# A change to a kernel

A Trainium2 kernel in raw Bass. Each change is traced through the code before it is run; then its result is given, and at the end why.

## The inputs

From the reference program:

~~~python
D_MODEL = 1024
BATCH = 1
SEQ = 128
DEPTH = 2
DEC_BATCH = 1
DEC_SEQ = 512
PAST_LEN = 128
GRID_W = 64
N_MIXERS = 4
DEEPNORM_ALPHA = (2.0 * DEPTH) ** 0.25
DEEPNORM_BETA = (8.0 * DEPTH) ** -0.25
ADA_CHUNKS = 6
NORM_EPS = 1e-5
M_HEADS = 4
M_DK = 128
M_DV = 256
M_CHUNK = 64
M_FGATE_BIAS = 3.0
G_HEADS = 4
G_DK = 128
G_DV = 256
G_GATE_RANK = 16
G_GATE_NORM = 16.0
G_CHUNK = 32
NA_HEADS = 16
NA_HD = 64
NA_ROWS = 8
NA_COLS = 16
NA_BAND = 2 * NA_COLS
NA_NCB = GRID_W // NA_COLS
MLA_HEADS = 16
MLA_Q_LORA = 512
MLA_KV_LORA = 256
MLA_NOPE = 64
MLA_ROPE = 32
MLA_VD = 64
ROPE_BASE = 10000.0
Q_BLOCK = 128
PEER_HEADS = 8
PEER_NKEYS = 128
PEER_EXPERTS = PEER_NKEYS * PEER_NKEYS
PEER_KDIM = 256
PEER_HALF = PEER_KDIM // 2
PEER_TOPK = 16
PEER_TBLOCK = 128
kernel_name = 'hybrid_diffusion_trunk_step'
~~~

The reference program's inputs, by name, type and shape:

~~~text
x_prompt: float32 [1, 128, 1024]
x_sample: float32 [1, 512, 1024]
c: float32 [1, 1024]
c_ctx: float32 [1024]
state_mlstm_C: float32 [1, 2, 4, 128, 256]
state_mlstm_n: float32 [1, 2, 4, 128]
state_mlstm_m: float32 [1, 2, 4]
state_gla_S: float32 [1, 2, 4, 128, 256]
cache_na_k: float32 [1, 128, 16, 64]
cache_na_v: float32 [1, 128, 16, 64]
cache_mla_ckv: float32 [1, 128, 256]
cache_mla_kpe: float32 [1, 128, 32]
ada_w: float32 [2, 1024, 6144]
ada_b: float32 [2, 6144]
ln_mix_g: float32 [2, 1024]
ln_mix_b: float32 [2, 1024]
ln_ffn_g: float32 [2, 1024]
ln_ffn_b: float32 [2, 1024]
mlstm_w_in: float32 [1024, 3088]
mlstm_b_gate: float32 [16]
mlstm_norm_w: float32 [1024]
mlstm_w_out: float32 [1024, 1024]
gla_w_in: float32 [1024, 3104]
gla_w_gate2: float32 [2, 16, 512]
gla_b_gate2: float32 [2, 512]
gla_norm_w: float32 [256]
gla_w_out: float32 [1024, 1024]
na_w_in: float32 [1024, 3072]
na_rpb: float32 [16, 15, 31]
na_w_out: float32 [1024, 1024]
mla_w_in: float32 [1024, 800]
mla_q_norm: float32 [512]
mla_w_qup: float32 [512, 1536]
mla_kv_norm: float32 [256]
mla_w_kvup: float32 [256, 2048]
mla_w_out: float32 [1024, 1024]
peer_w_q: float32 [2, 1024, 2048]
peer_subkeys: float32 [2, 8, 2, 128, 128]
peer_u: float32 [2, 16384, 1024]
peer_v: float32 [2, 16384, 1024]
~~~

## The kernel

This version passes the check below. Parts that the changes do not touch are left out, as marked.

~~~python
from contextlib import ExitStack
import numpy as np
import concourse.bass as bass
from concourse import mybir
F32 = mybir.dt.float32
U32 = mybir.dt.uint32
ALU = mybir.AluOpType
ACT = mybir.ActivationFunctionType
AX = mybir.AxisListType
P = 128
D = 1024
KD = D // P
HALF = 512
SEQ, DEC_SEQ = 128, 512
NT = (SEQ + DEC_SEQ) // P
# ... lines 16 to 19 left out
NH, DK, DV = 4, 128, 256
# ... lines 21 to 24 left out
EH, TOPK, NKEYS = 8, 16, 128
# ... lines 26 to 43 left out
    at, where = 0, {}
# ... lines 45 to 50 left out
def allocate(nc, ctx, const_cols):
    m = Mem()
    def sb(name, shape, dt=F32):
        return ctx.enter_context(nc.sbuf_tensor(name, shape, dt))
    m.X = sb("X", [P, NT, D])
    m.mod = sb("mod", [P, 3, 2, D])
    m.lnw = sb("lnw", [P, 2, D])
    m.cst = sb("cst", [P, const_cols])
    m.big = sb("big", [P, 2 * RING * D])
    m.wrk = sb("wrk", [P, 14336])
    m.W = m.wrk[:, 0:8192].rearrange("p (s k n) -> p s k n", s=2, k=KD)
    m.hT = m.wrk[:, 8192:13312].rearrange("p (t k n) -> p t k n", t=NT, k=KD)
    m.H = m.wrk[:, 8192:13312].rearrange("p (t n) -> p t n", t=NT)
    m.y = sb("y", [P, D])
    m.yT = sb("yT", [P, KD, P])
# ... lines 66 to 73 left out
    m.ps = ctx.enter_context(nc.psum_tensor("ps", [P, 8, HALF], F32))
# ... lines 75 to 77 left out
class Stage:
    def __init__(self, nc, name):
        self.nc, self.name, self.sems, self.ctx = nc, name, [], ExitStack()
    def sem(self, name):
        self.sems.append(self.nc.alloc_semaphore(f"{self.name}_{name}"))
        return self.sems[-1]
# ... lines 84 to 92 left out
FIRST = 2 * D // HALF
# ... lines 94 to 102 left out
        w_full = [st.sem(f"w_full{g}") for g in range(FIRST)]
        ps_full, row_done, c_loaded, c_step, stored, stream_in, cleared, bias_in, next_in = (
            st.sem(n) for n in ("ps_full", "row_done", "c_loaded", "c_step", "stored", "stream_in", "cleared",
                                "bias_in", "next_in"))
        slot = [m.big[:, g * KD * HALF:(g + 1) * KD * HALF].rearrange("p (k n) -> p k n", k=KD) for g in range(FIRST)]
        rows = m.scr[:, 0:FIRST * P]
# ... lines 109 to 163 left out
def project_and_rows(nc, m, a):
# ... lines 165 to 167 left out
    flat = lambda x: x.rearrange("p a n -> p (a n)")
# ... lines 169 to 171 left out
    KV, KH, SLOTS = 6, 3, 3
# ... lines 173 to 182 left out
    def at(parts, j):
        for x, first, n in parts:
            if first <= j < first + n:
                return x[:, (j - first) * P:(j - first + 1) * P]
    def spans(parts):
        for x, first, n in parts:
            layer, g = tasks[first]
            yield x, layer, slice(g * HALF, (g + n) * HALF)
    after_unit = lambda j: -(-(320 + 87 * j) // 69)
    with Stage(nc, "proj0") as st:
        w_full = [st.sem("w_full0"), st.sem("w_full1")]
        rows_in = [st.sem("rows_in_prompt"), st.sem("rows_in_latents")]
# ... lines 195 to 203 left out
        def _(sp):
            for c in range(2):
                for n in (1, 0):
                    row = a["rows"][0, c, n * D:(n + 1) * D]
                    sp.dma_start(m.mod[:, n, c, :], row.partition_broadcast(P)).then_inc(rows_in[c], 16)
            sp.dma_start(wg, w[:, :, NP_:NP_ + G]).then_inc(wg_full, 16)
            def load_rows_of(j):
                layer, g = tasks[j]
# ... lines 212 to 240 left out
        def _(dve):
# ... lines 242 to 255 left out
            def accumulate(j):
                if j >= 2:
                    dve.wait_ge(row_full, j - 1)
                for k in range(KV):
# ... lines 260 to 262 left out
                    for c in range(2):
                        part, weight = slot[i % SLOTS][:, k % KH, :], m.silu_c[:, k, c:c + 1]
                        if k == 0:
                            ins = dve.tensor_scalar(acc[j % 2][c], part, weight, None, ALU.mult)
                        else:
                            dve.wait_ge(acc_done, (j * KV + k - 1) * 2 + c + 1)
                            ins = dve.scalar_tensor_tensor(out=acc[j % 2][c], in0=part, scalar=weight, in1=acc[j % 2][c],
# ... lines 270 to 286 left out
        def _(pe):
            def transpose(t):
                pe.wait_ge(modulated, t * 2 + 2)
                if t > 0:
                    pe.wait_ge(copied, t)
                for k in range(KD):
                    tr = pe.transpose(m.ps[:, 5 + k // 4, (k % 4) * P:(k % 4 + 1) * P], m.y[:, k * P:(k + 1) * P],
                                      m.ident)
                tr.then_inc(transposed, 1)
# ... lines 296 to 329 left out
            done = 0
# ... lines 331 to 345 left out
        def _(act):
            def copy(t):
                act.wait_ge(transposed, t + 1)
                act.copy(flat(m.hT[:, t]), flat(m.ps[:, 5:7, :])).then_inc(copied, 1)
# ... lines 350 to 363 left out
    m.ident = view("ident")
# ... lines 365 to 379 left out
        self.sem, self.steps = sem, steps.split()
    def at(self, i, step):
        return i * len(self.steps) + self.steps.index(step) + 1
# ... lines 383 to 388 left out
def mlstm_scan(nc, m, a):
    FW, BW = 0, 1
    base = [m.wrk[:, 0:8192], m.mod[:].rearrange("p a c n -> p (a c n)")]
    at = [0]
# ... lines 393 to 415 left out
    with Stage(nc, "mlstm") as st:
# ... lines 417 to 478 left out
                    act.wait_ge(dve_[d].sem, dve_[d].at(i, "shifted"))
# ... lines 480 to 493 left out
        def _(pe):
# ... lines 495 to 498 left out
            def rows(i):
# ... lines 500 to 502 left out
            def round_(i, at_end=False):
                first = is_first(i)
                tiles = tiles_of(pe, i)
                for d in range(2):
# ... lines 507 to 511 left out
                    for n in range(2):
                        for h in range(NH):
                            tr = pe.transpose(bank(d, n)[:, h * P:(h + 1) * P],
# ... lines 515 to 526 left out
                for d in range(2):
                    pe.wait_ge(dve_[d].sem, dve_[d].at(i, "S"))
                    for h in range(NH):
                        tr = pe.transpose(bank(d, 0)[:, h * P:(h + 1) * P], E[d][:, h * P:(h + 1) * P], m.ident)
                    tr.then_inc(pe_[d].sem, 1)
                    for h in range(NH):
                        tr = pe.transpose(bank(d, 1)[:, h * P:(h + 1) * P], qs[d][:, h * P:(h + 1) * P], m.ident)
# ... lines 534 to 569 left out
        def _(dve):
# ... lines 571 to 590 left out
            def round_(i, at_end=False):
                first = is_first(i)
                tiles = tiles_of(dve, i)
# ... lines 594 to 596 left out
                    dve.wait_ge(ahead_pe[d].sem, ahead_pe[d].at(i, "rows"))
# ... lines 598 to 687 left out
NORM = "st0 st1 mv eps rstd centred gained"
def layer_norm(nc, dve, m, order, act_order, i, y, out, ready, passed, rows=None):
    stats, mv, rs = m.stat[:, 0:12], m.stat[:, 12:14], m.stat[:, 14:15]
    own = lambda step: dve.wait_ge(order.sem, order.at(i, step))
    rows = m.lnw if rows is None else rows
# ... lines 693 to 709 left out
def layer_norm_sqrt(act, m, order, act_order, i):
    act.wait_ge(order.sem, order.at(i, "eps"))
    act.activation(m.stat[:, 14:15], m.stat[:, 14:15], ACT.Sqrt).then_inc(act_order.sem, 1)
def mixer_output(nc, m, a, layer):
    w = a[("mlstm_w_out", "gla_w_out")[layer]].rearrange("(k p) n -> p k n", p=P)
    norm_w = a[("mlstm_norm_w", "gla_norm_w")[layer]]
    W = m.wrk[:, 0:KD * D].rearrange("p (k n) -> p k n", k=KD)
# ... lines 717 to 721 left out
    with Stage(nc, f"out{layer}") as st:
# ... lines 723 to 726 left out
        passed, norm_loaded, next_in = (st.sem(n) for n in ("passed", "norm_loaded", "next_in"))
# ... lines 728 to 730 left out
        def _(sp):
# ... lines 732 to 737 left out
            for n in (1, 0):
                for c in range(2):
                    row = a["rows"][layer, c, (3 + n) * D:(4 + n) * D]
# ... lines 741 to 748 left out
        def _(pe):
            def tile(t):
                first = is_first(t)
                pe.wait_ge(head.sem, head.at(t, "gated"))
                if not first:
                    pe.wait_ge(copied, t)
                for k in range(KD):
                    tr = pe.transpose(m.ps[:, k // 4, (k % 4) * P:(k % 4 + 1) * P], m.y[:, k * P:(k + 1) * P], m.ident)
                tr.then_inc(transposed, 1)
                if not first:
                    pe.wait_ge(rest.sem, rest.at(t - 1, "scaled"))
# ... lines 760 to 790 left out
        def _(dve):
            def head_norm(t):
# ... lines 793 to 803 left out
                dve.scalar_tensor_tensor(out=var, in0=var, scalar=float(layer == 1), in1=mv[:, :, 1], op0=ALU.mult,
                                         op1=ALU.add).then_inc(head.sem, 1)
                own("ms")
                dve.tensor_scalar(var, var, EPS, None, ALU.add).then_inc(head.sem, 1)
# ... lines 808 to 812 left out
                for h in range(NH):
                    y = m.y[:, h * DV:(h + 1) * DV]
                    if layer == 0:
                        ins = dve.tensor_scalar(y, hh(h), mv[:, h, 0:1], var[:, h:h + 1], ALU.subtract, ALU.mult)
                    else:
                        ins = dve.tensor_scalar(y, hh(h), var[:, h:h + 1], None, ALU.mult)
                    ins.then_inc(head.sem, 1)
# ... lines 820 to 825 left out
            def residual(t, c):
                dve.wait_ge(product, t + 1)
                if not is_first(t):
                    dve.wait_ge(rest.sem, rest.at(t - 1, "done"))
                dve.tensor_tensor(z, m.ps[:, 2:4, :].rearrange("p b n -> p (b n)"), m.mod[:, 2, c, :],
                                  ALU.mult).then_inc(rest.sem, 1)
                dve.wait_ge(rest.sem, rest.at(t, "scaled"))
                dve.scalar_tensor_tensor(out=z, in0=m.X[:, t, :], scalar=ALPHA, in1=z, op0=ALU.mult,
                                         op1=ALU.add).then_inc(rest.sem, 1)
# ... lines 835 to 843 left out
def load_rows(sp, m, a, layer, first, which, ln, sem, rows=None):
    for n in which:
        for c in range(2):
            row = a["rows"][layer, c, (first + n) * D:(first + n + 1) * D]
            sp.dma_start(m.mod[:, n, c, :], row.partition_broadcast(P)).then_inc(sem, 16)
    for n, name in enumerate(("g", "b")):
        sp.dma_start((m.lnw if rows is None else rows)[:, n, :], a[f"ln_{ln}_{name}"][layer].partition_broadcast(P)).then_inc(sem, 16)
ROUTE = ("mx0 mx1 ix0 ix1 cut0 cut1 mxb0 mxb1 ixb0 ixb1 idxf0 idxf cand mxc ixc cutc mxd neg ixd "
         "row col rc hot picked pair expert rsum gate")
# ... lines 853 to 865 stand in the diff
    return m.route_gate[:, (ROUTED + j) * TOPK:(ROUTED + j + 1) * TOPK]
def deferred_tile(m):
    return row_of(m.big, 2)
# ... lines 869 to 891 stand in the diff
    u, v = (a[name].rearrange("l e n -> (l e) n") for name in ("peer_u", "peer_v"))
    flat = lambda x: x.rearrange("p a n -> p (a n)")
    wq, sk = query_weights(m), sub_keys(m)
    ring_u = [row_of(m.wrk, r) for r in range(RU)]
    ring_v = [m.lnw[:, 0], m.lnw[:, 1], row_of(m.big, 14), row_of(m.big, 5)] + \
# ... lines 897 to 905 stand in the diff
        at[0] += n
        return m.qk[:, at[0] - n:at[0]]
    qh = [m.qhT[:, 0], m.qhT[:, 1]]
# ... lines 909 to 919 left out
    xm_ps = flat(m.ps[:, 4:6, :])
    three = lambda ap: ap.rearrange("p (a b) -> p a b", b=TOPK)
    four = lambda ap: ap.rearrange("p (c a b) -> p c a b", c=2, b=TOPK)
    sum_bank = lambda i: 6 * (i // 2 % 2)
# ... lines 924 to 930 stand in the diff
        route_pe = Order(st.sem("route_pe"), "qh scores")
        prep = Order(st.sem("prep"), "scaled shifted")
        gelu = Order(st.sem("gelu"), "sq cubic arg half weight")
        gelu_act = Order(st.sem("gelu_act"), "tanh")
        fin = Order(st.sem("fin"), NORM + " done")
# ... lines 936 to 944 stand in the diff
        block = st.block()
        @block.sync
        def _(sp):
            load_rows(sp, m, a, layer, 3, (2,), "ffn", rows_in, ln_rows)
            for n in range(1, EH // 2):
                for e in range(2):
# ... lines 951 to 956 stand in the diff
                    sp.wait_ge(fin.sem, fin.at(k, "done"))
                    sp.dma_start(y, m.X[:, t, :]).then_inc(stored, 16)
# ... lines 959 to 979 stand in the diff
                    for k in range(KD):
                        mm = pe.matmul(m.ps[:, 2, p * P:(p + 1) * P], wq[e][:, k, p * P:(p + 1) * P], xT[t][:, k, :],
                                       start=k == 0, stop=k == KD - 1)
                mm.then_inc(route_pe.sem, 1)
            def scores(R):
                pe.wait_ge(act_qh.sem, act_qh.at(R, "qh"))
                if R >= 1:
                    pe.wait_ge(act_scores.sem, act_scores.at(R - 1, "scores"))
                for p in range(2):
                    mm = pe.matmul(m.ps[:, 3, p * P:(p + 1) * P], qh[R % 2][:, p * P:(p + 1) * P],
                                   sk[:, routes[R][0], p * NKEYS:(p + 1) * NKEYS], start=True, stop=True)
                mm.then_inc(route_pe.sem, 1)
            def sum_v(i, r):
# ... lines 993 to 997 left out
                for h in range(2):
                    mm = pe.matmul(m.ps[:, b + h, :], diag[r], ring_v[r % RV][:, h * HALF:(h + 1) * HALF],
                                   start=r == 0 and i % 2 == 0, stop=r == on_pe(i) - 1 and i % 2 == 1)
                mm.then_inc(used_v, 1)
            def group(i):
# ... lines 1003 to 1008 stand in the diff
                        scores(coming[0])
                    if r == 10 and len(coming) == 2:
                        queries(coming[1])
                    if r == 14 and len(coming) == 2:
                        scores(coming[1])
            transpose(0)
            for R in range(2):
                queries(R)
                scores(R)
# ... lines 1018 to 1020 left out
            scores(2)
            pe.wait_ge(xT_copied, NT)
            for i in range(N):
# ... lines 1024 to 1033 stand in the diff
            def copy_scores(R):
                act.wait_ge(route_pe.sem, route_pe.at(R, "scores"))
                if R >= 1:
                    act.wait_ge(route.sem, route.at(R - 1, "cut1"))
                act.copy(s, m.ps[:, 3, 0:2 * NKEYS]).then_inc(act_scores.sem, 1)
# ... lines 1039 to 1041 left out
            def show_tile(p):
                if p >= 1:
                    act.wait_ge(used_u, p * 2 * TOPK)
                act.copy(xm_ps, xm[tile(2 * p)]).then_inc(shown, 1)
            def diagonal(i):
                act.wait_ge(gelu.sem, gelu.at(i, "weight"))
                for r in range(on_pe(i)):
                    if i >= 1:
                        act.wait_ge(used_v, (i - 1) * TOPK + r + 1)
                    act.activation(diag[r], m.ident, ACT.Copy, scale=wv[i % 2][:, r:r + 1]).then_inc(diagonals, 1)
            def group(i):
# ... lines 1053 to 1055 left out
                now = period_routes[i]
                coming = period_routes[i + 1] if i + 1 < N else []
                if i % 2 == 0 and i >= 2 and last_pair[tile(i - 2)] == i // 2 - 1 and tile(i - 2) in finished:
                    layer_norm_sqrt(act, m, fin, fin_act, finished.index(tile(i - 2)))
                if len(now) == 2:
                    copy_scores(now[1])
                if coming:
                    copy_queries(coming[0])
                if now:
                    exp(now[0])
                if coming:
                    copy_scores(coming[0])
                if len(now) == 2:
                    exp(now[1])
                if len(coming) == 2:
# ... lines 1071 to 1076 stand in the diff
            act.wait_ge(prep.sem, prep.at(0, "shifted"))
            show_tile(0)
            copy_queries(1)
            copy_xT(1)
            copy_xT(2)
            exp(0)
            copy_scores(1)
            copy_xT(3)
            copy_xT(4)
            copy_queries(2)
            exp(1)
# ... lines 1088 to 1094 stand in the diff
                if i >= 1 or r >= RU:
                    pool.wait_ge(used_u, i * TOPK + r + 1 - RU)
                pool.sem_inc(gather_passed, 1)
                pool.indirect_dma_start(ring_u[r % RU], None, u, bass.IndirectOffsetOnAxis(
                    ap=expert_slot(m, slot_at[work[i]])[:, r:r + 1], axis=0)).then_inc(landed_u[r % RU], 16)
            def row_v(i, r):
                if i >= 1 or r >= RV:
                    pool.wait_ge(used_v, i * TOPK + r + 1 - RV)
                elif r == 4:
                    pool.wait_ge(prep.sem, prep.at(NT - 1, "shifted"))
                pool.sem_inc(gather_passed, 1)
                pool.indirect_dma_start(ring_v[r % RV], None, v, bass.IndirectOffsetOnAxis(
                    ap=expert_slot(m, slot_at[work[i]])[:, r:r + 1], axis=0)).then_inc(landed_v[r % RV], 16)
# ... lines 1108 to 1118 left out
            for r in range(HALF_ROWS, TOPK):
                row_v(0, r)
                row_u(1, r)
            for i in range(1, N - 1):
                routed(i + 1)
                for r in range(TOPK):
                    row_v(i, r)
# ... lines 1126 to 1145 stand in the diff
                def own(step):
                    dve.wait_ge(route.sem, route.at(R, step))
                if k == 0:
                    dve.wait_ge(act_scores.sem, act_scores.at(R, "scores"))
# ... lines 1150 to 1152 left out
                elif k == 1:
# ... lines 1154 to 1210 left out
                elif k == 12:
                    own("picked")
                    dve.tensor_reduce(three(pair), four(hot), AX.X, ALU.add).then_inc(route.sem, 1)
                    own("pair")
                    dve.scalar_tensor_tensor(out=expert_slot(m, slot), in0=half(pair, 0), scalar=float(NKEYS),
                                             in1=half(pair, 1), op0=ALU.mult, op1=ALU.add).then_inc(route.sem, 1)
# ... lines 1217 to 1221 left out
            def dot(i, r):
# ... lines 1223 to 1225 left out
                dve.wait_ge(landed_u[r % RU], (i * 2 + r // RU + 1) * 16)
                dve.scalar_tensor_tensor(out=ring_u[r % RU], in0=ring_u[r % RU], scalar=1.0, in1=xm_ps, op0=ALU.mult,
                                         op1=ALU.mult, accum_out=act_u[i % 2][:, r:r + 1]).then_inc(used_u, 1)
            def gelu_argument(i):
                own, b = lambda step: dve.wait_ge(gelu.sem, gelu.at(i, step)), i % 2
                dve.wait_ge(used_u, (i + 1) * TOPK)
                dve.tensor_tensor(t1[b], act_u[b], act_u[b], ALU.mult).then_inc(gelu.sem, 1)
                own("sq")
                dve.tensor_scalar(t1[b], t1[b], 0.044715, 1.0, ALU.mult, ALU.add).then_inc(gelu.sem, 1)
                own("cubic")
                dve.tensor_tensor(t1[b], t1[b], act_u[b], ALU.mult).then_inc(gelu.sem, 1)
            def gelu_weight(i):
                b = i % 2
                dve.wait_ge(gelu_act.sem, gelu_act.at(i, "tanh"))
                dve.scalar_tensor_tensor(out=wv[b], in0=tanh[b], scalar=1.0, in1=act_u[b], op0=ALU.add, op1=ALU.mult)\
                    .then_inc(gelu.sem, 1)
                dve.wait_ge(gelu.sem, gelu.at(i, "half"))
                dve.tensor_tensor(wv[b], wv[b], gate_slot(m, slot_at[work[i]]), ALU.mult).then_inc(gelu.sem, 1)
# ... lines 1244 to 1256 stand in the diff
                t, b = tile(2 * p), sum_bank(2 * p)
                last = p == N // 2 - 1
                dve.wait_ge(used_v, (p + 1) * 2 * TOPK - (HALF_ROWS if last else 0))
                dve.wait_ge(summed, p + NT)
                sums = flat(m.ps[:, b:b + 2, :])
                if last:
                    dve.wait_ge(tail_done, HALF_ROWS)
                    dve.tensor_tensor(tail_acc, sums, tail_acc, ALU.add).then_inc(tail_done, 1)
                    dve.wait_ge(tail_done, HALF_ROWS + 1)
                    sums = tail_acc
                dve.tensor_tensor(gated, sums, m.mod[:, 2, min(t, 1), :], ALU.mult).then_inc(gate_sums.sem, 1)
                dve.wait_ge(gate_sums.sem, gate_sums.at(p, "gated"))
                dve.tensor_tensor(m.X[:, t, :], m.X[:, t, :], gated, ALU.add).then_inc(summed, 1)
                if last_pair[t] == p and t in finished:
                    k = finished.index(t)
                    dve.wait_ge(summed, NT + p + 1)
# ... lines 1273 to 1278 stand in the diff
                if now:
                    route_piece(now[0], 0)
                gelu_weight(i)
                done = 1
                for r in range(TOPK):
                    if i + 1 < N:
# ... lines 1285 to 1296 stand in the diff
                dot(0, r)
                if r < 14:
                    route_piece(1, r)
# ... lines 1300 to 1307 stand in the diff
                period(i)
            tail_sum()
            add_sums(N // 2 - 1)
class Beside:
    def __init__(self, m, st, first, ring_u, ring_v):
        self.m, self.first, self.ring_u, self.ring_v = m, first, ring_u, ring_v
        self.landed_u = [st.sem(f"landed_u{r}") for r in range(len(ring_u))]
        self.landed_v = [st.sem(f"landed_v{r}") for r in range(len(ring_v))]
        self.used_u, self.used_v, self.gather_passed = (st.sem(n) for n in ("used_u", "used_v", "gather_passed"))
        self.gelu = Order(st.sem("gelu"), "sq cubic arg half weight")
        self.gelu_act = Order(st.sem("gelu_act"), "tanh")
        self.xm, self.acc = deferred_tile(m), m.diag[:]
        at = 2 * ROUTED * TOPK
        four = [m.route_gate[:, at + n * 2 * TOPK:at + (n + 1) * 2 * TOPK] for n in range(4)]
        self.act_u, self.tanh_u, self.wv, self.t1 = ([x[:, 0:TOPK], x[:, TOPK:2 * TOPK]] for x in four)
    def gather(self, pool, u, v):
        ru, rv = len(self.ring_u), len(self.ring_v)
        def row_u(i):
            if i >= ru:
                pool.wait_ge(self.used_u, i + 1 - ru)
            pool.sem_inc(self.gather_passed, 1)
            pool.indirect_dma_start(self.ring_u[i % ru], None, u, bass.IndirectOffsetOnAxis(
                ap=expert_slot(self.m, SLOTS_OWN + self.first + i // TOPK)[:, i % TOPK:i % TOPK + 1], axis=0)) \
                .then_inc(self.landed_u[i % ru], 16)
# ... lines 1332 to 1347 left out
    def rows(self, dve):
        def dot(i):
            b, r = i // TOPK % 2, i % TOPK
            n = i % len(self.ring_u)
            dve.wait_ge(self.landed_u[n], (i // len(self.ring_u) + 1) * 16)
            dve.scalar_tensor_tensor(out=self.ring_u[n], in0=self.ring_u[n], scalar=1.0, in1=self.xm, op0=ALU.mult,
                                     op1=ALU.mult, accum_out=self.act_u[b][:, r:r + 1]).then_inc(self.used_u, 1)
        def argument(j):
            own, b = lambda step: dve.wait_ge(self.gelu.sem, self.gelu.at(j, step)), j % 2
            dve.wait_ge(self.used_u, (j + 1) * TOPK)
            dve.tensor_tensor(self.t1[b], self.act_u[b], self.act_u[b], ALU.mult).then_inc(self.gelu.sem, 1)
            own("sq")
            dve.tensor_scalar(self.t1[b], self.t1[b], 0.044715, 1.0, ALU.mult, ALU.add).then_inc(self.gelu.sem, 1)
            own("cubic")
            dve.tensor_tensor(self.t1[b], self.t1[b], self.act_u[b], ALU.mult).then_inc(self.gelu.sem, 1)
        def weights(j):
# ... lines 1364 to 1370 left out
            dve.wait_ge(self.gelu.sem, self.gelu.at(j, "weight"))
        def sum_v(i):
            weight = self.wv[i // TOPK % 2][:, i % TOPK:i % TOPK + 1]
            n = i % len(self.ring_v)
            dve.wait_ge(self.landed_v[n], (i // len(self.ring_v) + 1) * 16)
            if i == 0 and self.first == 0:
                ins = dve.tensor_scalar(self.acc, self.ring_v[n], weight, None, ALU.mult)
            else:
                if i > 0:
                    dve.wait_ge(self.used_v, i)
                ins = dve.scalar_tensor_tensor(out=self.acc, in0=self.ring_v[n], scalar=weight, in1=self.acc,
                                               op0=ALU.mult, op1=ALU.add)
            ins.then_inc(self.used_v, 1)
# ... lines 1384 to 1390 left out
        for j in range(PER_STAGE):
            weights(j)
            for r in range(TOPK):
# ... lines 1394 to 1396 left out
                if i < PER_STAGE * TOPK:
                    dot(i)
                    yield
                    if i % TOPK == TOPK - 1:
# ... lines 1401 to 1406 stand in the diff
    u, v = (a[name].rearrange("l e n -> (l e) n") for name in ("peer_u", "peer_v"))
    BANKS = 5
    K, c = len(tiles), min(tiles[0], 1)
    flat = lambda x: x.rearrange("p a n -> p (a n)")
    wg = flat(m.yT[:])[:, 0:KD * 32].rearrange("p (k g) -> p k g", k=KD)[:, :, 0:G]
    TANH_AFTER = [3, 9, 15]
    with Stage(nc, f"proj1_{K}") as st:
        w_full = [st.sem("w_full0"), st.sem("w_full1")]
        rows_in, wg_full, ps_full, ps_read, modulated, transposed, copied = (
            st.sem(n) for n in ("rows_in", "wg_full", "ps_full", "ps_read", "modulated", "transposed", "copied"))
        if together:
            beside = Beside(m, st, 0,
                            [m.lnw[:, 0], m.lnw[:, 1], row_of(m.big, 0), row_of(m.big, 1), m.mod[:, 2, 0], m.mod[:, 2, 1]],
                            [row_of(m.wrk, 8), row_of(m.big, 15), row_of(m.qk, 0), row_of(m.qk, 1), row_of(m.wrk, 13)])
# ... lines 1421 to 1433 stand in the diff
            @block.gpsimd
            def _(pool):
                beside.gather(pool, u, v)
# ... lines 1437 to 1443 stand in the diff
                    dve.wait_ge(transposed, k)
                dve.scalar_tensor_tensor(out=m.y[:], in0=m.mod[:, 1, c, :], scalar=1.0, in1=m.X[:, t, :], op0=ALU.add,
# ... lines 1446 to 1453 stand in the diff
        def _(pe):
            def transpose(k):
                pe.wait_ge(modulated, k * 2 + 2)
                if k > 0:
                    pe.wait_ge(copied, k)
                for n in range(KD):
# ... lines 1460 to 1471 stand in the diff
                if i >= BANKS:
                    pe.wait_ge(ps_read, i - BANKS + 1)
                for k in range(KD):
                    mm = pe.matmul(m.ps[:, i % BANKS, :], m.hT[:, t, k, :], m.W[:, g % 2, k, :],
                                   start=k == 0, stop=k == KD - 1)
                mm.then_inc(ps_full, 1)
            pe.wait_ge(wg_full, 16)
            for t in tiles:
                for k in range(KD):
                    mm = pe.matmul(m.ps[:, 7, t * G:(t + 1) * G], m.hT[:, t, k, :], wg[:, k, :],
                                   start=k == 0, stop=k == KD - 1)
            mm.then_inc(ps_full, 1)
        @block.scalar
        def _(act):
# ... lines 1486 to 1495 stand in the diff
                               ACT.Copy if g < NG - 2 else ACT.Silu).then_inc(ps_read, 1)
                if together and i in TANH_AFTER:
                    beside.tanh(act, TANH_AFTER.index(i))
            act.wait_ge(ps_full, NG * K + 1)
            first, last = tiles[0], tiles[-1] + 1
            act.copy(m.gates[:, first:last, 0:G],
                     m.ps[:, 7, first * G:last * G].rearrange("p (t g) -> p t g", t=K)).then_inc(ps_read, 1)
# ... lines 1503 to 1505 left out
def gla_scan(nc, m, a, rounds):
    base = [m.wrk[:, 0:8192], m.mod[:].rearrange("p a c n -> p (a c n)")]
    at = [0]
# ... lines 1509 to 1539 left out
    with Stage(nc, f"gla{len(rounds)}") as st:
# ... lines 1541 to 1548 left out
        if latents:
            beside = Beside(m, st, PER_STAGE, [m.lnw[:, 0], m.lnw[:, 1], row_of(m.big, 0), row_of(m.big, 1)],
                            [row_of(m.wrk, 8), row_of(m.wrk, 6), row_of(m.qk, 0), row_of(m.qk, 1)])
            fin = Order(st.sem("fin"), "gated added " + NORM + " done")
            fin_act = Order(st.sem("fin_act"), "sqrt")
# ... lines 1554 to 1639 left out
        def _(pe):
# ... lines 1641 to 1649 left out
            def round_(i, last=False):
                tiles = tiles_at(i)
                for d, t in enumerate(tiles):
                    if not is_first(i):
                        pe.wait_ge(dve_[d].sem, dve_[d].at(i - 1, "S3"))
                    for n in range(2):
                        for h in range(NH):
                            tr = pe.transpose(bank(d, n)[:, h * P:(h + 1) * P],
# ... lines 1658 to 1680 left out
                for d in range(2):
                    pe.wait_ge(dve_[d].sem, dve_[d].at(i, "A"))
                    for h in range(NH):
                        tr = pe.transpose(bank(d, 1)[:, h * P:(h + 1) * P], A[d][:, h * P:(h + 1) * P], m.ident)
# ... lines 1685 to 1711 left out
        def _(dve):
# ... lines 1713 to 1725 left out
            def round_(i, last=False):
                tiles = tiles_at(i)
# ... lines 1728 to 1730 left out
                for d in range(2):
# ... lines 1732 to 1739 left out
                    for j in range(NB):
                        kb = heads(KB[d][:, j * HALF:(j + 1) * HALF])[:, :, keys(d, j)]
                        src = heads(bcS[d])[:, :, keys(d, j)]
                        if before(d, j) is None:
                            ins = dve.tensor_scalar(kb, src, -1.0, None, ALU.mult)
                        else:
                            edge = heads(bcS[d])[:, :, before(d, j):before(d, j) + 1]
                            ins = dve.tensor_tensor(kb, edge.to_broadcast([P, NH, src.shape[2]]), src, ALU.subtract)
# ... lines 1748 to 1791 left out
            rows = beside.rows(dve) if latents else iter(())
# ... lines 1793 to 1807 left out
                dve.wait_ge(fin.sem, fin.at(0, "gated"))
# ... lines 1809 to 1815 left out
        for layer in range(LAYERS):
# ... lines 1817 to 1853 left out
~~~

## The check

Each version is built for the chip and then run in the instruction-level simulator with its race detector on. The run must end, and the outputs must be finite and agree with the reference within bounds. A version can fail by a data race, a semaphore race, a deadlock, NaN or inf, wrong values, a read of memory that it has not written, or a refusal by the build. The simulator fills memory that was never written with NaN and refuses most reads of bytes that still belong to an earlier tile.

## Change 1, to the kernel above

~~~diff
--- before.py
+++ after.py
@@ -853,13 +853,14 @@
 DEFERRED = [(h, 0) for h in range(2, EH)]
 PER_STAGE = len(DEFERRED) // 2
 SLOTS_OWN = 6
+LAST_GROUPS = [(0, 0), (1, 0)]
 def row_of(buf, i):
     return buf[:, i * D:(i + 1) * D]
 def query_weights(m):
     return [m.big[:, 3 * e * D:(3 * e + 2) * D].rearrange("p (k n) -> p k n", k=KD) for e in range(2)]
 def sub_keys(m):
     return m.big[:, 6 * D:8 * D].rearrange("p (g n) -> p g n", g=EH)
-ROUTED = SLOTS_OWN + len(DEFERRED)
+ROUTED = SLOTS_OWN + len(DEFERRED) + len(LAST_GROUPS)
 def expert_slot(m, j):
     return m.route_gate[:, j * TOPK:(j + 1) * TOPK].bitcast(U32)
 def gate_slot(m, j):
@@ -869,23 +870,25 @@
 def peer(nc, m, a, layer):
     RU = RV = 8
     HALF_ROWS = TOPK // 2
-    deferred = DEFERRED if layer == 0 else []
-    segments = [[(h + e, t) for t in range(NT) for e in range(2) if (h + e, t) not in deferred]
-                for h in range(0, EH, 2)]
-    work = [g for segment in segments for g in segment]
+    leads = layer == 0
+    deferred, last_groups = (DEFERRED, LAST_GROUPS) if leads else ([], [])
+    early = deferred + last_groups
+    order = [1, 2, 3, 4, 0] if leads else list(range(NT))
+    segments = [[(h + e, t) for t in order for e in range(2) if (h + e, t) not in early] for h in range(0, EH, 2)]
+    work = [g for segment in segments for g in segment] + last_groups
     N = len(work)
     first_of = [work.index(segment[0]) for segment in segments]
     extra_at = {}
-    for j, g in enumerate(deferred):
-        extra_at[first_of[g[0] // 2] + 1 + 3 * (j % 2)] = g
+    for g in early:
+        extra_at[first_of[g[0] // 2] + 1 + 3 * (g[0] % 2)] = g
     routes, period_routes = list(work[0:2]), []
     for i in range(N):
-        now = work[i + 2:i + 3] + ([extra_at[i]] if i in extra_at else [])
-        period_routes.append([routes.index(g) if g in routes else len(routes) + now.index(g) for g in now])
+        now = [g for g in work[i + 2:i + 3] if g not in early] + ([extra_at[i]] if i in extra_at else [])
+        period_routes.append([len(routes) + n for n in range(len(now))])
         routes += now
     route_of = [routes.index(g) for g in work]
-    slot_at = {g: SLOTS_OWN + j for j, g in enumerate(deferred)}
-    slot_at.update({g: i % SLOTS_OWN for i, g in enumerate(work)})
+    slot_at = {g: i % SLOTS_OWN for i, g in enumerate(work)}
+    slot_at.update({g: SLOTS_OWN + j for j, g in enumerate(early)})
     turn_of = lambda R: routes[R][0] // 2
     last_use = {(turn_of(R), routes[R][0] % 2): R for R in range(len(routes))}
     w_q = a["peer_w_q"][layer].rearrange("(k p) n -> p k n", p=P)
@@ -897,9 +900,13 @@
              [m.mod[:, n, c, :] for n in range(2) for c in range(2)]
     xm = [deferred_tile(m)] + [row_of(m.wrk, 7 + t) for t in range(1, NT)]
     xT = [row_of(m.big, 8 + t).rearrange("p (k n) -> p k n", k=KD) for t in range(NT - 1)] + [m.yT[:]]
-    gated = row_of(m.wrk, 12)
+    gated = row_of(m.big, 15)
     ln_rows = m.big[:, 12 * D:14 * D].rearrange("p (a n) -> p a n", a=2)
-    tail_acc = row_of(m.big, 3)
+    tail_ring = [row_of(m.big, j) for j in (0, 1, 3, 4, 10, 11, 12, 13)] if leads else ring_u
+    tail_acc = flat(m.yT[:]) if leads else row_of(m.big, 3)
+    next_mod = [row_of(m.big, 6 + n) for n in range(2)]
+    next_y = [row_of(m.big, 8 + n) for n in range(2)]
+    next_w = a["gla_w_in"].rearrange("(k p) n -> p k n", p=P)
     diag = [x[:, r * P:(r + 1) * P] for x in (m.y, m.diag) for r in range(KD)]
     at = [0]
     def small(n):
@@ -924,7 +931,9 @@
     on_pe = lambda i: HALF_ROWS if i == N - 1 else TOPK
     tile = lambda i: work[i][1]
     last_pair = {work[i][1]: i // 2 for i in range(N)}
-    finished = [t for t in range(NT) if last_pair[t] >= N // 2 - NT]
+    finished = [t for t in order if t not in [g[1] for g in deferred]]
+    NEXT_AFTER = {N - 2: {5: 0, 9: 1}, N - 1: {1: 2, 4: 3}} if leads else {}
+    NEXT_TURNED = {N - 2: {8: 0, 12: 1}, N - 1: {2: 2, 5: 3}} if leads else {}
     with Stage(nc, f"peer{layer}") as st:
         route = Order(st.sem("route"), ROUTE)
         act_qh, act_scores, act_exp = (Order(st.sem(f"act_{n}"), n) for n in ("qh", "scores", "exp"))
@@ -936,9 +945,12 @@
         gate_sums = Order(st.sem("gate_sums"), "gated")
         fin_act = Order(st.sem("fin_act"), "sqrt")
         stored, tail_done = st.sem("stored"), st.sem("tail_done")
+        next_rows, next_in, next_ready, next_turned, next_copied = (
+            st.sem(n) for n in ("next_rows", "next_in", "next_ready", "next_turned", "next_copied"))
         w_full = [st.sem("w_full0"), st.sem("w_full1")]
         landed_u = [st.sem(f"landed_u{r}") for r in range(RU)]
         landed_v = [st.sem(f"landed_v{r}") for r in range(RV)]
+        landed_tail = [st.sem(f"landed_tail{r}") for r in range(HALF_ROWS)]
         rows_in, used_u, used_v, diagonals, summed, xT_done, xT_copied, passed, gather_passed, shown = (
             st.sem(n) for n in ("rows_in", "used_u", "used_v", "diagonals", "summed", "xT_done",
                                 "xT_copied", "passed", "gather_passed", "shown"))
@@ -951,6 +963,15 @@
                     sp.wait_ge(route_pe.sem, route_pe.at(last_use[n - 1, e], "qh"))
                     sp.dma_start(wq[e], w_q[:, :, (n * 2 + e) * 2 * P:(n * 2 + e + 1) * 2 * P]).then_inc(w_full[e], 16)
             sp.wait_ge(rows_in, 16 * 4)
+            if leads:
+                sp.wait_ge(route_pe.sem, route_pe.at(len(routes) - 1, "scores"))
+                for n in (1, 0):
+                    row = a["rows"][layer + 1, 1, n * D:(n + 1) * D]
+                    sp.dma_start(next_mod[n], row.partition_broadcast(P)).then_inc(next_rows, 16)
+                for b in range(2):
+                    sp.wait_ge(used_u, N * TOPK - 4 * (1 - b))
+                    sp.dma_start(m.W[:, b], next_w[:, :, b * HALF:(b + 1) * HALF]).then_inc(next_in, 16)
+                sp.wait_ge(next_in, 32)
             if layer == LAYERS - 1:
                 for k, t in enumerate(finished):
                     y = a["y_prompt"][0] if t == 0 else a["y_sample"][0, (t - 1) * P:t * P, :]
@@ -959,21 +980,32 @@
                 sp.wait_ge(stored, 16 * NT)
         @block.tensor
         def _(pe):
-            def transpose(t):
-                pe.wait_ge(prep.sem, prep.at(t, "shifted"))
-                if t >= 2:
-                    pe.wait_ge(xT_copied, t - 1)
+            def transpose(n):
+                t = order[n]
+                pe.wait_ge(prep.sem, prep.at(n, "shifted"))
+                if n >= 2:
+                    pe.wait_ge(xT_copied, n - 1)
                 for k in range(KD):
-                    tr = pe.transpose(m.ps[:, 6 * (t % 2) + k // 4, (k % 4) * P:(k % 4 + 1) * P],
+                    tr = pe.transpose(m.ps[:, 6 * (n % 2) + k // 4, (k % 4) * P:(k % 4 + 1) * P],
                                       xm[t][:, k * P:(k + 1) * P], m.ident)
                 tr.then_inc(xT_done, 1)
+            def turn_next(n):
+                pe.wait_ge(next_ready, 2 * (n + 1))
+                if n == 0:
+                    pe.wait_ge(act_scores.sem, act_scores.at(len(routes) - 1, "scores"))
+                else:
+                    pe.wait_ge(next_copied, n)
+                for k in range(KD):
+                    tr = pe.transpose(m.ps[:, 2 + k // 4, (k % 4) * P:(k % 4 + 1) * P],
+                                      next_y[n % 2][:, k * P:(k + 1) * P], m.ident)
+                tr.then_inc(next_turned, 1)
             def queries(R):
                 h, t = routes[R]
                 e = h % 2
                 if h >= 2:
                     pe.wait_ge(w_full[e], h // 2 * 16)
                 if h < 2:
-                    pe.wait_ge(xT_copied, t + 1)
+                    pe.wait_ge(xT_copied, order.index(t) + 1)
                 if R >= 1:
                     pe.wait_ge(act_qh.sem, act_qh.at(R - 1, "qh"))
                 for p in range(2):
@@ -1003,6 +1035,8 @@
                 coming = period_routes[i + 1] if i + 1 < N else []
                 for r in range(on_pe(i)):
                     sum_v(i, r)
+                    if r in NEXT_TURNED.get(i, {}):
+                        turn_next(NEXT_TURNED[i][r])
                     if r == 3 and len(coming) >= 1:
                         queries(coming[0])
                     if r == 7 and len(coming) >= 1:
@@ -1024,10 +1058,13 @@
                 group(i)
         @block.scalar
         def _(act):
-            def copy_xT(t):
-                act.wait_ge(xT_done, t + 1)
-                b = 6 * (t % 2)
-                act.copy(flat(xT[t]), flat(m.ps[:, b:b + 2, :])).then_inc(xT_copied, 1)
+            def copy_xT(n):
+                act.wait_ge(xT_done, n + 1)
+                b = 6 * (n % 2)
+                act.copy(flat(xT[order[n]]), flat(m.ps[:, b:b + 2, :])).then_inc(xT_copied, 1)
+            def copy_next(n):
+                act.wait_ge(next_turned, n + 1)
+                act.copy(flat(m.hT[:, n + 1]), flat(m.ps[:, 2:4, :])).then_inc(next_copied, 1)
             def copy_queries(R):
                 act.wait_ge(route_pe.sem, route_pe.at(R, "qh"))
                 act.copy(qh[R % 2], m.ps[:, 2, 0:2 * P]).then_inc(act_qh.sem, 1)
@@ -1071,6 +1108,8 @@
                     copy_queries(coming[1])
                 if i % 2 == 0 and i + 2 < N:
                     show_tile(i // 2 + 1)
+                for n in NEXT_TURNED.get(i, {}).values():
+                    copy_next(n)
             copy_xT(0)
             copy_queries(0)
             copy_scores(0)
@@ -1088,7 +1127,8 @@
             copy_scores(2)
             for i in range(N):
                 group(i)
-            layer_norm_sqrt(act, m, fin, fin_act, len(finished) - 1)
+            if not leads:
+                layer_norm_sqrt(act, m, fin, fin_act, len(finished) - 1)
         @block.gpsimd
         def _(pool):
             def row_u(i, r):
@@ -1126,20 +1166,24 @@
                     row_u(i + 1, r)
             for r in range(HALF_ROWS):
                 row_v(N - 1, r)
-                pool.wait_ge(used_u, (N - 1) * TOPK + HALF_ROWS + r + 1)
+                if not leads:
+                    pool.wait_ge(used_u, (N - 1) * TOPK + HALF_ROWS + r + 1)
+                elif r == 0:
+                    pool.wait_ge(fin.sem, fin.at(len(finished) - 1, "done"))
                 pool.sem_inc(gather_passed, 1)
-                pool.indirect_dma_start(ring_u[r], None, v, bass.IndirectOffsetOnAxis(
+                pool.indirect_dma_start(tail_ring[r], None, v, bass.IndirectOffsetOnAxis(
                     ap=expert_slot(m, slot_at[work[N - 1]])[:, HALF_ROWS + r:HALF_ROWS + r + 1], axis=0)) \
-                    .then_inc(landed_u[r], 16)
+                    .then_inc(landed_tail[r], 16)
         @block.vector
         def _(dve):
             half = lambda x, p: x[:, p * TOPK:(p + 1) * TOPK]
             key = lambda x, p: x[:, p * NKEYS:(p + 1) * NKEYS]
-            def prepare(t):
+            def prepare(n):
+                t = order[n]
                 c = min(t, 1)
                 dve.scalar_tensor_tensor(out=xm[t], in0=m.mod[:, 1, c, :], scalar=1.0, in1=m.X[:, t, :], op0=ALU.add,
                                          op1=ALU.mult).then_inc(prep.sem, 1)
-                dve.wait_ge(prep.sem, prep.at(t, "scaled"))
+                dve.wait_ge(prep.sem, prep.at(n, "scaled"))
                 dve.tensor_tensor(xm[t], xm[t], m.mod[:, 0, c, :], ALU.add).then_inc(prep.sem, 1)
             def route_piece(R, k):
                 slot = slot_at[routes[R]]
@@ -1244,13 +1288,13 @@
             def tail_sum():
                 for k in range(HALF_ROWS):
                     weight = wv[(N - 1) % 2][:, HALF_ROWS + k:HALF_ROWS + k + 1]
-                    dve.wait_ge(landed_u[k], (N * 2 + 1) * 16)
+                    dve.wait_ge(landed_tail[k], 16)
                     if k == 0:
                         dve.wait_ge(gelu.sem, gelu.at(N - 1, "weight"))
-                        ins = dve.tensor_scalar(tail_acc, ring_u[k], weight, None, ALU.mult)
+                        ins = dve.tensor_scalar(tail_acc, tail_ring[k], weight, None, ALU.mult)
                     else:
                         dve.wait_ge(tail_done, k)
-                        ins = dve.scalar_tensor_tensor(out=tail_acc, in0=ring_u[k], scalar=weight, in1=tail_acc,
+                        ins = dve.scalar_tensor_tensor(out=tail_acc, in0=tail_ring[k], scalar=weight, in1=tail_acc,
                                                        op0=ALU.mult, op1=ALU.add)
                     ins.then_inc(tail_done, 1)
             def add_sums(p):
@@ -1273,6 +1317,17 @@
                     if k > 0:
                         dve.wait_ge(fin.sem, fin.at(k - 1, "done"))
                     layer_norm(nc, dve, m, fin, fin_act, k, m.X[:, t, :], m.X[:, t, :], None, passed, ln_rows)
+            def modulate_next(n):
+                t, y = n + 1, next_y[n % 2]
+                if n == 0:
+                    dve.wait_ge(next_rows, 32)
+                if n >= 2:
+                    dve.wait_ge(next_turned, n - 1)
+                dve.wait_ge(fin.sem, fin.at(finished.index(t), "done"))
+                dve.scalar_tensor_tensor(out=y, in0=next_mod[1], scalar=1.0, in1=m.X[:, t, :], op0=ALU.add,
+                                         op1=ALU.mult).then_inc(next_ready, 1)
+                dve.wait_ge(next_ready, 2 * n + 1)
+                dve.tensor_tensor(y, y, next_mod[0], ALU.add).then_inc(next_ready, 1)
             def period(i):
                 now = period_routes[i]
                 gelu_argument(i)
@@ -1285,12 +1340,14 @@
                         dot(i + 1, r)
                     if r == 2 and i % 2 == 0 and i >= 2:
                         add_sums(i // 2 - 1)
+                    if r in NEXT_AFTER.get(i, {}):
+                        modulate_next(NEXT_AFTER[i][r])
                     for _ in range(len(now)):
                         if done < 14 * len(now):
                             route_piece(now[done // 14], done % 14)
                             done += 1
-            for t in range(3):
-                prepare(t)
+            for n in range(3):
+                prepare(n)
             for k in range(14):
                 route_piece(0, k)
             for r in range(TOPK):
@@ -1300,8 +1357,9 @@
                 if r in (0, 2):
                     prepare(3 + r // 2)
                 if r >= 4 and r % 2 == 0 and r < 4 + 2 * NT:
-                    t = (r - 4) // 2
-                    dve.wait_ge(prep.sem, prep.at(t, "scaled"))
+                    n = (r - 4) // 2
+                    t = order[n]
+                    dve.wait_ge(prep.sem, prep.at(n, "scaled"))
                     dve.tensor_scalar(m.X[:, t, :], m.X[:, t, :], ALPHA, None, ALU.mult).then_inc(summed, 1)
             dve.wait_ge(rows_in, 16 * 4)
             for i in range(N):
@@ -1401,6 +1459,7 @@
                         argument(i // TOPK)
 def project_second(nc, m, a, tiles):
     layer, together = 1, len(tiles) > 1
+    in_place = 2 if together else 0
     w_in = a["gla_w_in"]
     G = w_in.shape[1] - NP_
     w = w_in.rearrange("(k p) n -> p k n", p=P)
@@ -1421,13 +1480,15 @@
         block = st.block()
         @block.sync
         def _(sp):
-            for n in (1, 0):
-                row = a["rows"][layer, c, n * D:(n + 1) * D]
-                sp.dma_start(m.mod[:, n, c, :], row.partition_broadcast(P)).then_inc(rows_in, 16)
+            if not together:
+                for n in (1, 0):
+                    row = a["rows"][layer, c, n * D:(n + 1) * D]
+                    sp.dma_start(m.mod[:, n, c, :], row.partition_broadcast(P)).then_inc(rows_in, 16)
             for g in range(NG):
                 if g >= 2:
                     sp.wait_ge(ps_full, (g - 1) * K)
-                sp.dma_start(m.W[:, g % 2], w[:, :, g * HALF:(g + 1) * HALF]).then_inc(w_full[g % 2], 16)
+                if g >= in_place:
+                    sp.dma_start(m.W[:, g % 2], w[:, :, g * HALF:(g + 1) * HALF]).then_inc(w_full[g % 2], 16)
                 if g == 1:
                     sp.dma_start(wg, w[:, :, NP_:NP_ + G]).then_inc(wg_full, 16)
         if together:
@@ -1437,7 +1498,7 @@
         @block.vector
         def _(dve):
             rows = beside.rows(dve) if together else iter(())
-            for k, t in enumerate(tiles):
+            for k, t in enumerate([] if together else tiles):
                 if k == 0:
                     dve.wait_ge(rows_in, 32)
                 else:
@@ -1446,8 +1507,6 @@
                                          op1=ALU.mult).then_inc(modulated, 1)
                 dve.wait_ge(modulated, k * 2 + 1)
                 dve.tensor_tensor(m.y[:], m.y[:], m.mod[:, 0, c, :], ALU.add).then_inc(modulated, 1)
-                for _ in range(3):
-                    next(rows, None)
             for _ in rows:
                 pass
         @block.tensor
@@ -1460,12 +1519,13 @@
                     tr = pe.transpose(m.ps[:, 5 + n // 4, (n % 4) * P:(n % 4 + 1) * P], m.y[:, n * P:(n + 1) * P],
                                       m.ident)
                 tr.then_inc(transposed, 1)
-            transpose(0)
+            if not together:
+                transpose(0)
             for i in range(NG * K):
                 g, t = i // K, tiles[i % K]
-                if i % K == 0:
-                    pe.wait_ge(w_full[g % 2], (g // 2 + 1) * 16)
-                if g == 0:
+                if i % K == 0 and g >= in_place:
+                    pe.wait_ge(w_full[g % 2], ((g - in_place) // 2 + 1) * 16)
+                if g == 0 and not together:
                     if i + 1 < K:
                         transpose(i + 1)
                     pe.wait_ge(copied, i + 1)
@@ -1486,10 +1546,11 @@
             def copy(k):
                 act.wait_ge(transposed, k + 1)
                 act.copy(flat(m.hT[:, tiles[k]]), flat(m.ps[:, 5:7, :])).then_inc(copied, 1)
-            copy(0)
+            if not together:
+                copy(0)
             for i in range(NG * K):
                 g, t = i // K, tiles[i % K]
-                if g == 0 and i + 1 < K:
+                if g == 0 and i + 1 < K and not together:
                     copy(i + 1)
                 act.wait_ge(ps_full, i + 1)
                 act.activation(m.proj[:, t, g * HALF:(g + 1) * HALF], m.ps[:, i % BANKS, :],
~~~

### Trace

1. Inventory, in diff order.
   - Constants: `LAST_GROUPS` added, `ROUTED` 12 → 14.
   - `peer` schedule: `order`, `early`, `work`, `extra_at`, `period_routes`, `slot_at`.
   - Buffers: `gated` wrk 12 → big 15; `tail_ring`, `tail_acc` (yT), `next_mod` (big 6, 7), `next_y` (big 8, 9).
   - `finished`, `NEXT_AFTER`, `NEXT_TURNED`; five `next_*` semaphores and eight `landed_tail`.
   - SP: next rows, and W halves into wrk 0..7.
   - PE: `transpose(n)`, `turn_next` in banks 2, 3. ACT: `copy_xT(n)`, `copy_next` into hT.
   - Pool: tail gathers. DVE: `prepare(n)`, `tail_sum`, `modulate_next`.
   - `project_second`: when together, no rows, no modulation or transposes, groups 0 and 1 of W in place.

2. Schedule, layer 0. Each segment has 4 tiles × 2 heads = 8 groups; four of them plus 2 give N = 34, as before (40 − 6). `first_of` = 0, 8, 16, 24. Extras land at periods 1, 4, 9, 12, 17, 20, 25, 28. Periods 30 and 31 would route work[32] and work[33], but `g not in early` drops them. Routes: 32 + 8 = 40, the last in period 29. Period 1 gives R = [3, 4], so the indices match the `routes` list. Layer 1 has empty `early`, N = 40.

3. Do query weights get replaced too soon? Segment 0 routes through period 5, with (0,0) at 1 and (1,0) at 4. Work[8] = (2,1) is routed in period 6. Turns are monotone, and SP waits on `last_use[n - 1, e]`, so both extras precede the reload.

4. Slots. Early groups hold 6..13; deferred ones keep 6..11, which `Beside` reads at `SLOTS_OWN + self.first + i // TOPK`. Its scratch starts at 2·14·16 = 448 and ends at 576 columns. The allocation of `route_gate` is among the omitted lines, so its width cannot be checked; growth is 256 bytes per partition.

5. Start-up. `order` = 1,2,3,4,0. Routes 0 and 1 are tile 1, needing `xT_copied` 1; route 2 is (0,2), needing 2, the same counts as before. (0,0) needs 5, but PE waits `xT_copied, NT` before its group loop. `show_tile(0)` reads xm[1] after `prep.at(0, "shifted")`, which is order[0] = 1. X scaling waits `prep.at(n, "scaled")` for the same tile. Indices agree.

6. Completion. Last pairs are tile 1:12, 2:13, 3:14, 4:15, 0:16. `finished` = [1,2,3,4]. ACT takes square roots in groups 26, 28, 30, 32, matching `add_sums` 12..15. Pair 16 is tile 0, not finished, so dropping the trailing sqrt under `if not leads` leaves no DVE waiter. Layer 1 keeps it for tile 4.

7. Are the reused big rows free?
   - `next_mod` (sub keys): SP waits `route_pe` scores of route 39, after which nothing reads the keys.
   - `next_y` (xT[0], xT[1]): DVE itself waited `act_scores` 39, downstream of every query matmul.
   - `tail_ring` rows 0,1,3,4 (wq), 10,11 (xT) and 12,13 (`ln_rows`): Pool waits `fin.at(3, "done")`, reached in period 32 after the final use of `ln_rows`; by then route 39 is over. Row 2, the deferred tile, is skipped.
   - `tail_acc` in yT was xT[4]; queries are over too. yT holds 1024 columns, the needed size.
   - big 15: no printed user in `peer`; the omitted scratch lines do not show one.

8. W halves. m.W[:, 0] is wrk 0..3. SP waits `used_u` ≥ 544 − 4 = 540 = 33·16 + 12, so dot(33,11), the last user of ring row 3, has finished. The second waits 544. No gather is outstanding there, since tail gathers go to `tail_ring`.

9. hT. `copy_next(n)` writes hT[n+1], wrk 9 + n, rows 9..12. xm[2..4] are wrk 9..11. Their last SBUF reader is `show_tile(15)` in ACT group 28; the copies begin in group 32 and wait for `next_turned`, which follows PE's wait on `next_ready`, and so DVE's wait on `shown` for that `show_tile`. Row 12 was `gated`, now moved. Closed.

10. PSUM 2 and 3. turn_next(0) waits `act_scores` of route 39, and scores(39) itself waited `act_qh` 39, so both banks were read. Later turns wait `next_copied, n`; the copy waits `next_turned, n + 1`. Sums use banks 0, 1, 6, 7 and xm_ps 4, 5. The Trainium skill's PSUM page forbids two engines in one bank at once; these waits separate them.

11. Does period 32 deadlock? DVE r = 2 needs ACT's sqrt, which follows diagonal(32); that waits `used_v` up to 512, PE group 31. DVE r = 5 modulates tile 1: `next_rows` 32 comes from SP. PE after r = 8 waits `next_ready` 2; dot(33,5) needs row_v(32,5) and row_u(33,5), neither needing PE's eighth row. PE after r = 12 waits ready 4 from DVE r = 9; row_v(32,9) needs `used_v` 514, given by sum_v(32,1). ACT copies 0 and 1, then enters group 33.

12. Period 33. gelu_weight(33) needs tanh after copy_next(1), reachable by step 11. modulate_next(2) waits `next_turned` 1, and (3) waits 2, so `next_y` reuse is guarded. PE turns after r = 2 and 5, within its eight rows; diagonal(33) needs `used_v` ≤ 520, already passed, before ACT copies 2 and 3. `fin` indices 2 and 3 are complete. No cycle.

13. Tail. `landed_tail[k]` gets one +16 and the wait is 16, in both layers. Layer 1 uses `ring_u` after the old `used_u` wait. add_sums(16) waits 544 − 8 = 536 and reads banks 0, 1, then gates with mod[:, 2, 0], correct for tile 0.

14. `project_second`, four tiles. First W DMA is g = 2 on `w_full[0]`: PE waits ((2−2)//2+1)·16 = 16; g = 4 waits 32. SP waits `ps_full` (g−1)·K before overwriting. hT 1..4 and W 0, 1 hold the values: SP ended on `next_in` 32. The modulation used rows[1, 1] with scale row 1 and shift row 0, as the removed code did. The transposes in banks 5 and 6 vanish together with their waits: `copied` on PE, `transposed` on ACT and DVE. `for _ in rows` still drains every dot and sum, so `beside.tanh` is fed. `Beside` rings use wrk 8, 13, big 0, 1, 15, lnw, mod 2 and qk, none of them hT 1..4 or W.

15. Weighing. No ordering or value fault follows from the printed lines. The riskiest access is the early W load over `ring_u`, closed by `sp.wait_ge(used_u, N * TOPK - 4 * (1 - b))`. Remaining doubt lies in the omitted `route_gate` width and hidden users of big 15. The forecast is a pass.

Verdict before the run: it passes the check (chance of passing: 80 in 100).

### Result

The version passed the check. It also gave the right result on a Trainium2 chip.

## Why change 1 passed

A near version failed with a semaphore race:

~~~text
SemaphoreRace: Pool (I-13509) increments semaphore 120:peer0_landed_u0 from 1088 to 1104 and is not ordered after DVE (I-17550)'s wait for it >= 1088, which can be met by Pool (I-13429) (incremented it to 1088) and also by this update: on hardware the wait may pass after either.
~~~

From that version to this one:

~~~diff
--- before.py
+++ after.py
@@ -951,4 +951,5 @@
         landed_u = [st.sem(f"landed_u{r}") for r in range(RU)]
         landed_v = [st.sem(f"landed_v{r}") for r in range(RV)]
+        landed_tail = [st.sem(f"landed_tail{r}") for r in range(HALF_ROWS)]
         rows_in, used_u, used_v, diagonals, summed, xT_done, xT_copied, passed, gather_passed, shown = (
             st.sem(n) for n in ("rows_in", "used_u", "used_v", "diagonals", "summed", "xT_done",
@@ -1173,5 +1174,5 @@
                 pool.indirect_dma_start(tail_ring[r], None, v, bass.IndirectOffsetOnAxis(
                     ap=expert_slot(m, slot_at[work[N - 1]])[:, HALF_ROWS + r:HALF_ROWS + r + 1], axis=0)) \
-                    .then_inc(landed_u[r], 16)
+                    .then_inc(landed_tail[r], 16)
         @block.vector
         def _(dve):
@@ -1288,5 +1289,5 @@
                 for k in range(HALF_ROWS):
                     weight = wv[(N - 1) % 2][:, HALF_ROWS + k:HALF_ROWS + k + 1]
-                    dve.wait_ge(landed_u[k], (N * 2 + 1) * 16)
+                    dve.wait_ge(landed_tail[k], 16)
                     if k == 0:
                         dve.wait_ge(gelu.sem, gelu.at(N - 1, "weight"))
~~~

The fragile place is the tail gather's completion count. For layer 0 the change drops Pool's `pool.wait_ge(used_u, (N - 1) * TOPK + HALF_ROWS + r + 1)` and waits once for `fin.at(len(finished) - 1, "done")`. With N = 34, DVE reaches that "done" in `add_sums(15)`, period 32, r = 2. `dot(33, 8)` comes later, at r = 8, and waits for `landed_u[0]` ≥ (33·2 + 1 + 1)·16 = 1088. So a tail gather need not be behind that wait.

In the near version the tail gather incremented the same semaphore, 1088 to 1104. The message names this: Pool's increment is not ordered after a DVE wait for 1088 on `peer0_landed_u0`. The value fits `dot(33, 8)`. The rule comes from the message: a wait that a later increment can also meet is a race when that increment is ordered neither after the wait nor after the increments that the wait counted. The DMA page gives the hazard: two DMAs in flight on one semaphore can fill its count before the earlier has landed. The near version on a chip is not run.

Before the change the `used_u` wait put each tail gather after the dot, thus after its wait. Layer 1 still has it. Now `.then_inc(landed_tail[r], 16)` gives each tail slot one increment and `dve.wait_ge(landed_tail[k], 16)` one wait, so `landed_u` carries only the `row_u` gathers. The data stay apart too: `tail_ring` is not `ring_u` in layer 0.

The trace in hindsight. The forecast was right. Step 13 decided it: "`landed_tail[k]` gets one +16 and the wait is 16". That closes the count. The trace did not say why `landed_u` could no longer serve: for layer 0 the removed `used_u` wait had ordered the increment to 1104 after the wait for 1088. Step 7 covered the matching row reuse. Steps 4 and 7 left the `route_gate` width and hidden users of big 15 open, in left-out lines; the build and the pass settle both for this version. Step 11's order of `diagonal(32)` before the square root also rests on left-out lines.

To carry over. When a gather's wait on its consumer is removed because the destination buffer moved, check whether that wait also ordered the gather's increment after an earlier wait on the same semaphore; if so, and nothing else orders the increment after that wait or after the increments it counted, and the increment can also meet that wait, it is a race: such an order or a semaphore of its own for the moved gather cures it.
